# A change to a kernel

A Trainium2 kernel in raw Bass. Each change is traced through the code before it is run; then its result is given, and at the end why.

## The inputs

From the reference program:

~~~python
D_MODEL = 2048
BATCH = 1
SEQ = 256
DEPTH = 2
A_WIDTH = D_MODEL // 2
B_WIDTH = D_MODEL - A_WIDTH
A_GROUPS = 8
A_GROUP_DIM = A_WIDTH // A_GROUPS
CHUNK = 128
CONV_WIDTH = 3
ATTN_HEAD_DIM = 128
ATTN_HEADS = D_MODEL // ATTN_HEAD_DIM
DILATED_BRANCHES = ((128, 1), (512, 4), (2048, 16))
ATTN_BLOCK = 128
ROPE_THETA = 10000.0
FFN_DIM = 4 * D_MODEL
N_EVEN = (DEPTH + 1) // 2
N_ODD = DEPTH // 2
RMS_EPS = 1e-6
LN_EPS = 1e-5
ROPE_DIM = 64
Q_BLOCK = 128
NORM_EPS = 1e-6
NEG_INF = -1e30
DA_HEADS = 4
DA_QK_DIM = 64
DA_V_DIM = 128
DA_WIDTH = DA_HEADS * DA_V_DIM
DA_SUBLN_EPS = 1e-5
SW_HEADS = 16
SW_KV_HEADS = 2
SW_HEAD_DIM = 64
SW_WINDOW = 128
SW_WIDTH = SW_HEADS * SW_HEAD_DIM
SW_KV_WIDTH = SW_KV_HEADS * SW_HEAD_DIM
MLA_HEADS = 4
MLA_NOPE_DIM = 128
MLA_ROPE_DIM = 64
MLA_V_DIM = 128
MLA_Q_RANK = 512
MLA_KV_RANK = 512
MLA_WIDTH = MLA_HEADS * MLA_V_DIM
D_MIX = DA_WIDTH + SW_WIDTH + MLA_WIDTH
D_IN = 5952
_drawn_inputs = setup_inputs
def setup_inputs(seed=0):
    out = dict(first_inputs(seed))
    for name, value in second_inputs(seed + 1).items():
        if name != "x":
            out[name + "_2"] = value
    return out
def setup_inputs(seed=0):
    import zlib
    import numpy as np
    out = dict(_drawn_inputs(seed))
    spreads = {}
    factors = {'pre_norm_w_2': 3.189,
     'post_norm_w_2': 4.845,
     'diff_lambda_q1_2': 3.382,
     'diff_lambda_k1_2': 3.653,
     'diff_lambda_q2_2': 8.0,
     'diff_lambda_k2_2': 4.761,
     'diff_subln_w_2': 8.0,
     'sink_logits_2': 7.836,
     'mla_q_norm_w_2': 8.0,
     'mla_kv_norm_w_2': 8.0}
    for name, (base, spread) in spreads.items():
        noise = np.random.default_rng([zlib.crc32(name.encode()), seed]).standard_normal(out[name].shape)
        drawn = base * np.exp(spread * noise) if base else spread * noise
        out[name] = jnp.asarray(drawn.astype(out[name].dtype))
    for name, factor in factors.items():
        out[name] = (out[name] * factor).astype(out[name].dtype)
    return out
~~~

## The kernel

This version passes the check below. Parts that the changes do not touch are left out, as marked.

~~~python
import math
import numpy as np
import concourse.bass as bass
from concourse import mybir
from contextlib import ExitStack
F32 = mybir.dt.float32
F32R = mybir.dt.float32r
I32 = mybir.dt.int32
ACT = mybir.ActivationFunctionType
ALU = mybir.AluOpType
AXIS_X = mybir.AxisListType.X
P = 128
TOKENS = 256
TB = TOKENS // P
D = 2048
KB = D // P
UNITS = 16
LAYERS = 2
A_BLOCKS = 8
WIDE = 4 * P
KT_WIDE = UNITS // 4
HALF_CHUNKS = [(0, 2), (2, 4)]
WARM = 11
# ... lines 24 to 29 stand in the diff
N_QKV = 3 * HEADS
N_DA = 4 * DA_HEADS
N_KV = 4
N_SW = 2 * SW_BLOCKS
N_LATENT = 8
N_MLA = 2 * MLA_HEADS
N_LAYER2 = N_DA + N_KV + N_SW + N_LATENT + N_MLA + N_OUT
# ... lines 37 to 42 left out
C_LAYER2 = C_MLP1 + N_MLP
# ... lines 44 to 52 left out
LOADED = CHUNKS + AHEAD
# ... lines 54 to 58 left out
LATENT = 4
COLS = 3 * P
NORMS = 6
G_PRE = 0
# ... lines 63 to 73 left out
def build(nc, stream, x_t, x_rows, columns, gains_post, lambdas, w_spatial, b_spatial, positions, tables, out):
    ctx = ExitStack()
    with ctx:
        def sb(name, shape, dt=F32):
            return ctx.enter_context(nc.sbuf_tensor(name, shape, dt))
        sems = {}
        def sem(name):
            if name not in sems:
                sems[name] = ctx.enter_context(nc.semaphore(name))
# ... lines 83 to 90 stand in the diff
        with nc.sbuf_tensor("x_squares", [P, KB, TOKENS], F32) as x_squares, \
                nc.sbuf_tensor("x_in", [P, KB, TOKENS], F32) as x_in:
            pass
        inner = sb("inner", [P, KB, 2, TOKENS], F32R)
# ... lines 95 to 106 left out
        ident = consts[:, 0:P]
# ... lines 108 to 113 left out
        rope2 = sb("rope2", [P, 2, TOKENS])
        rope_s = sb("rope_s", [P, 2, TOKENS])
        y = sb("y", [P, 2, TOKENS])
        scaled = sb("scaled", [P, 2, TOKENS])
# ... lines 118 to 122 left out
        scale_pre = sb("scale_pre", [P, TOKENS])
        scale_lat = sb("scale_lat", [P, 2, TOKENS])
        swapped = sb("swapped", [P, TOKENS])
        turned = sb("turned", [P, TOKENS])
        q_t = sb("q_t", [P, TOKENS])
        k_t = sb("k_t", [P, TOKENS])
        v_t = sb("v_t", [P, TOKENS])
        v_four = sb("v_four", [P, TB, WIDE])
# ... lines 131 to 136 stand in the diff
        gate = sb("gate", [P, TOKENS])
        diff_gates = [gate[:, :], rope_q[:, 0, :]]
        tanh_g = sb("tanh_g", [P, TOKENS])
        prob = sb("prob", [P, 2, COLS])
        prob_t = sb("prob_t", [P, 2, COLS])
# ... lines 142 to 148 stand in the diff
            return small[:, 2 * bank:2 * bank + 2] if t is None else small[:, 2 * bank + t:2 * bank + t + 1]
        def denom(bank, t=None):
            return small[:, 4 + 2 * bank:6 + 2 * bank] if t is None else small[:, 4 + 2 * bank + t:5 + 2 * bank + t]
        def inverse(bank, t=None):
# ... lines 153 to 155 left out
        mean_of, root_of = small[:, 16:18], small[:, 18:20]
        av_moments, av_var, av_root = small[:, 20:24], small[:, 24:26], small[:, 26:28]
        post_sums = sums[:, 0:TB * GROUPS].rearrange("p (n g) -> p n g", n=TB)
        pre_sums = sums[:, 8:8 + TB * GROUPS].rearrange("p (n g) -> p n g", n=TB)
        post_part, post_mean, post_root = sums[:, 16:18], sums[:, 18:20], sums[:, 20:22]
# ... lines 161 to 166 stand in the diff
        score = [psum_bank(f"score{i}") for i in range(2)]
        head_out = psum_bank("head_out")
        extra = psum_bank("extra")
# ... lines 170 to 172 left out
        high_ready, low_ready = sem("high_ready"), sem("low_ready")
        product_done, summed = sem("product_done"), sem("summed")
# ... lines 175 to 178 left out
        def at(value):
            return max(value, 0)
        def rows(n):
            return slice(n * P, (n + 1) * P)
# ... lines 183 to 190 left out
        def _(sp):
            def load(c):
                sp.dma_start(raw[:, c % 4, :], stream[c]).then_inc(landed[c % 4], 16)
# ... lines 194 to 197 left out
            def load_input(i):
                blocks = slice(KT_WIDE * i, KT_WIDE * (i + 1))
                sp.dma_start(x_in[:, blocks, :], x_t[:, blocks, :]).then_inc(sem(f"x_landed_{i}"), 16)
# ... lines 201 to 232 left out
        def _(pe):
# ... lines 234 to 240 left out
            def product(c, s, x, units=UNITS, hooks=None, bank=None, freed=None, order=None, flip=False, first=True,
                        last=True):
                order = order or list(range(units))
                first_of[0] = None if flip or not first else order[0]
                def high_pass():
                    pe.wait_ge(high_ready, c + 1)
                    for kt in order:
                        if hooks and kt in hooks:
                            hooks[kt]()
                        mm = high_unit(s, kt, x, bank, flip and kt == order[-1])
                    return mm
                def low_pass():
                    pe.wait_ge(low_ready, c + 1)
                    for kt in order:
                        mm = low_unit(s, kt, x, not flip and last and kt == order[-1], flip and kt == order[0], bank)
                    return mm
                pe.wait_ge(summed, at(c - 3) if freed is None else freed)
                if flip:
                    low_pass()
                    mm = high_pass()
                else:
                    high_pass()
                    mm = low_pass()
                mm.then_inc(product_done, 1)
# ... lines 265 to 279 left out
            def wide_low(c, i, s, x, bank, units=range(KT_WIDE), low=None):
                pe.wait_ge(*(low or (low_ready, c + 1)))
                for a in units:
                    kt = KT_WIDE * i + a
                    for n in range(TB):
                        mm = nc.tensor.matmul(acc[bank + n][:, :], x[:, kt, 0, n * P:(n + 1) * P],
                                              w_low[:, s, a * WIDE:(a + 1) * WIDE], start=False, stop=(kt == KB - 1),
                                              skip_group_check=True)
# ... lines 288 to 372 left out
            def input_group(c, n, banks, out0):
# ... lines 374 to 386 left out
                one_half(c, 0, 1, xs, banks, ready=first(1), hooks={fourth: lambda: turn_rows(m, 3)}, low_last=False)\
                    .then_inc(product_done, 1)
                one_half(c + 1, 1, 1, xs, banks, ready=first(1), low_last=False,
                         hooks={4: lambda: turn_rows(m, 4), 8: lambda: turn_rows(m, 5)}).then_inc(product_done, 1)
# ... lines 391 to 398 left out
            def spread(r):
                pe.wait_ge(sem("root_ready"), r + 1)
                for n in range(TB):
                    mm = nc.tensor.transpose(extra[:, n * P:(n + 1) * P], root_of[:, n:n + 1].to_broadcast([P, P]), ident)
                mm.then_inc(sem("spread_done"), 1)
            def scores(u, bank, pairs, q_ready):
                q_ready()
                pe.wait_ge(sem("prob_t_ready"), at(u - 1))
# ... lines 407 to 410 left out
                mm.then_inc(sem("scores_done"), 1)
            def turn_prob(u, bank, count=1):
                pe.wait_ge(sem("prob_ready"), u + count)
# ... lines 414 to 426 stand in the diff
                    pe.wait_ge(sem("v_four_ready"), TB * four + TB)
                pe.wait_ge(sem(free), at(o))
# ... lines 429 to 434 left out
            def mlp_section(c0, split0, n, r, m, off, out0):
                def turn_up():
                    for half in range(TB):
                        pe.wait_ge(sem("up_squared"), TB * (m // 2) + half + 1)
# ... lines 439 to 465 left out
            for _ in range(WARM):
                nc.tensor.matmul(extra[:, 0:TOKENS], kr_pair[:, 0, 0:P], kr_pair[:, 1, :], start=True, stop=True,
                                 skip_group_check=True)
# ... lines 469 to 511 left out
            def dilated_scores(hd):
                def ready():
                    pe.wait_ge(sem("rotated"), 2 * hd + 2)
# ... lines 515 to 517 left out
            for i in range(HEADS // 4):
# ... lines 519 to 523 left out
                else:
                    pe.wait_ge(summed, c - 2)
# ... lines 526 to 547 left out
            out_section(C_OUT1, 2, 80, ((2, 3), (0, 1)), C_OUT1 - 2, 5 * FINAL_GROUPS, hooks={
                0: {2: lambda: dilated_weigh(hd - 1), 6: lambda: dilated_scores(hd)},
# ... lines 550 to 556 stand in the diff
                        pe.wait_ge(sem("rotated"), rot0 + 2 * hd + 2)
                    for j in range(2):
                        a = j * (P // 2)
                        scores(u0 + 2 * hd + j, j, [(q_t[a:a + P // 2, :], k_t[a:a + P // 2, :])], ready)
# ... lines 561 to 567 stand in the diff
                        pe.wait_ge(sem("scale_ready"), 5 + 3 * l)
                    for n in range(TB):
                        mm = nc.tensor.transpose(extra[:, rows(n)], head_rows[:, rows(n)], ident)
# ... lines 571 to 573 left out
                def diff_weigh(hd):
                    values = v_four[:, :, hd * P:(hd + 1) * P]
                    pe.wait_ge(sem("prob_t_ready"), u0 + 2 * hd + 2)
                    pe.wait_ge(sem("v_four_ready"), TB * (HEADS // 4 + 2 * l + 1))
                    pe.wait_ge(sem("out_read"), o0 + hd)
# ... lines 579 to 585 left out
                for hd in range(DA_HEADS):
                    for j in range(3):
# ... lines 588 to 599 left out
                            diff_scores(hd)
                        if j == 2 and hd > 0:
# ... lines 602 to 614 stand in the diff
                def window_weigh(b):
                    for j in range(2):
                        a = j * (P // 2)
                        weigh(u0 + 8 + 2 * b + j, j, vw_nat, source0 + DA_HEADS + b, part=(a, a + P // 2),
                              free="source_ready")
                def window(i, first):
                    for g in range(2):
                        b, c = 2 * i + g, c0 + N_DA + N_KV + 4 * i + 2 * g
                        lone = first and g == 0
                        product(c, 2 * g, xs)
                        product(c + 1, 2 * g + 1, xs, hooks={13: lambda: diff_out(DA_HEADS - 1)} if lone
                                else {14: lambda: window_turns(b - 1)})
# ... lines 627 to 633 stand in the diff
                window(0, True)
                for i in range(1, SW_BLOCKS // 2):
                    window(i, False)
                def latent_stat(k):
# ... lines 638 to 646 stand in the diff
                    if i == LATENT:
                        latent_stat(0)
                def latent_products(c, s, where, base, freed, hook=None):
                    pe.wait_ge(high_ready, c + 1)
                    pe.wait_ge(*freed)
                    pe.wait_ge(sem("latent_ready"), 2 * LATENT * (l + 1))
                    for m in range(len(where)):
                        for kt in range(LATENT):
                            w = w_high[:, s, (LATENT * m + kt) * P:(LATENT * m + kt + 1) * P]
                            for part in range(2):
                                nc.tensor.matmul(where[m], w, latent[:, base[m] + kt, part, :],
                                                 start=(m % 2 == 0 and kt == 0 and part == 0), stop=False,
                                                 skip_group_check=True)
                    if hook:
                        hook()
                    pe.wait_ge(low_ready, c + 1)
# ... lines 663 to 667 left out
                    mm.then_inc(product_done, 1)
                def halves(*banks):
                    return [acc[b][:, a:a + TOKENS] for b in banks for a in (0, TOKENS)]
                def latent_values(c, s, banks, hook):
                    pe.wait_ge(high_ready, c + 1)
# ... lines 673 to 677 left out
                    pe.wait_ge(low_ready, c + 1)
# ... lines 679 to 681 left out
                    mm.then_inc(product_done, 1)
# ... lines 683 to 685 left out
                            pe.wait_ge(sem("rotated"), rot0 + 19 + hd // 2)
# ... lines 687 to 714 left out
        def _(act):
# ... lines 716 to 719 left out
            def ahead(c, s, units=UNITS):
                high(c + AHEAD, (s + AHEAD) % 4, units)
# ... lines 722 to 725 left out
            def passage(m, c, last_sum, gain_read):
                def turn(k):
# ... lines 728 to 731 left out
                    for b in range(KT_WIDE):
                        kt = KT_WIDE * j + b
                        nc.scalar.activation(xs[:, kt, 0, rows(n)], turn_banks[k % 3][:, b * P:(b + 1) * P], ACT.Copy,
                                             scale=column(G_PRE + KB * (m + 1) + kt)).then_inc(sem("xs_high"), 1)
# ... lines 736 to 792 left out
                act.wait_ge(sem("source_ready"), src + 1)
# ... lines 794 to 832 left out
            def swap(rot, c, s, half, to=swapped, free=None):
                act.wait_ge(summed, c + 1)
                act.wait_ge(sem("rot_sin"), at(rot) if free is None else free)
                exchange(y[:, s % 2, :], half, to)
            def exchange(src, half, to=swapped):
                for a in range(0, P, half):
                    b = a + half if (a // half) % 2 == 0 else a - half
                    cp = nc.scalar.activation(to[a:a + half, :], src[b:b + half, :], ACT.Copy)
                cp.then_inc(sem("swapped_ready"), 1)
# ... lines 842 to 849 left out
            def copy_prob(u, bank, count=1):
# ... lines 851 to 860 stand in the diff
            def input_high(a, b):
                for kt in range(a, b):
                    nc.scalar.activation(xs[:, kt, 0, :], x_in[:, kt, :], ACT.Copy, scale=column(G_PRE + kt))\
                        .then_inc(sem("xs_high"), 1)
            def half_high(c, p):
                a, b = HALF_CHUNKS[p]
                act.wait_ge(landed[c] if p else sem(f"half_landed_{c}"), 16)
                nc.scalar.activation(w_high[:, c, a * WIDE:b * WIDE], raw[:, c, a * WIDE:b * WIDE], ACT.Copy)\
                    .then_inc(high_ready if p else sem("half_high"), 1)
# ... lines 870 to 885 left out
            def gelu_av(g):
                act.wait_ge(product_done, 4 * g + 4)
                act.wait_ge(sem("root_ready"), 1)
                for n in range(TB):
                    nc.scalar.activation(a_v[:, n, g * WIDE:(g + 1) * WIDE], acc[2 * g + n][:, :], ACT.Gelu_apprx_tanh,
                                         scale=root_of[:, n:n + 1]).then_inc(sem("av_copied"), 1)
# ... lines 892 to 902 left out
                        act.wait_ge(sem("source_ready"), at(2 * j))
# ... lines 904 to 925 left out
            def copy_four(i, banks, r, done, free):
                act.wait_ge(product_done, done)
                act.wait_ge(sem("root_ready"), r + 1)
                act.wait_ge(sem("head_done"), free)
# ... lines 930 to 962 left out
            head_high(hd)
# ... lines 964 to 970 stand in the diff
                    nc.scalar.activation(tanh_g[:, :], scaled[:, 1, :], ACT.Tanh, scale=0.5)\
# ... lines 972 to 980 left out
                ahead(c0 + 2, 2)
                ahead(c0 + 3, 3)
                copy_four(HEADS // 4 + 2 * l, (0, 1), 4 + 7 * l, c0 + 4, done0)
                for hd in range(DA_HEADS):
# ... lines 985 to 1012 stand in the diff
                        copy_prob(u0 + 8 + 2 * b + j, j)
                def window(i, first):
                    for g in range(2):
                        b, c = 2 * i + g, c0 + N_DA + N_KV + 4 * i + 2 * g
# ... lines 1017 to 1023 stand in the diff
                            window_copies(b - 1)
                        ahead(c + 1, 2 * g + 1)
                        gate_tanh(DA_HEADS + b)
                        if lone:
# ... lines 1028 to 1036 left out
                for i in range(N_LATENT):
# ... lines 1038 to 1041 left out
                    nc.scalar.activation(latent[:, i, 0, :], scaled[:, i % 2, :], ACT.Copy,
                                         scale=latent_gain(l, i)).then_inc(sem("latent_high"), 1)
                    if i % LATENT > 1:
                        act.wait_ge(sem("latent_added"), (2 * l + i // LATENT) * (LATENT - 1) + i % LATENT - 1)
                    elif i or l:
                        act.wait_ge(sem("latent_added"), (2 * l + i // LATENT) * (LATENT - 1))
                    nc.scalar.activation(latent_sq[:, i % 2, :], scaled[:, i % 2, :], ACT.Square)\
# ... lines 1049 to 1054 stand in the diff
                for pair in range(2):
                    act.wait_ge(product_done, c + 2)
                    act.wait_ge(sem("rot_sin"), rot0 + 18 + pair)
# ... lines 1058 to 1086 left out
        def _(pool):
            def root(r, used, count):
                pool.wait_ge(sem("mean_ready"), r + 1)
                pool.wait_ge(sem(used), count)
                nc.gpsimd.tensor_tensor(root_of, mean_of, minus_half[:, :], ALU.pow).then_inc(sem("root_ready"), 1)
# ... lines 1092 to 1134 left out
        def _(dve):
# ... lines 1136 to 1140 left out
            def ahead(c, s, units=UNITS):
                low(c + AHEAD, (s + AHEAD) % 4, units)
            def sum_halves(c, s, bank=None, count=1):
                dve.wait_ge(product_done, c + 1)
                V.tensor_reduce(y[:, s % 2, :],
                                acc[s if bank is None else bank][:, :].rearrange("p (a t) -> p t a", a=2),
                                AXIS_X, ALU.add)\
                    .then_inc(summed, count)
            def scale_by(to, c, s, scale, done):
                dve.wait_ge(summed, c + 1)
                V.tensor_tensor(to, y[:, s % 2, :], scale, ALU.mult).then_inc(sem(done), 1)
            def mean(r, count, eps, stat_sem, value):
                dve.wait_ge(sem(stat_sem), value)
                dve.wait_ge(sem("root_ready"), at(r))
# ... lines 1155 to 1242 left out
                dve.wait_ge(sem("root_ready"), r)
# ... lines 1244 to 1283 left out
                dve.wait_ge(sem("root_ready"), r + 1)
                for n in range(TB):
                    V.tensor_scalar(v_four[:, n, :], acc[2 - off + n][:, :], root_of[:, n:n + 1], 0.0, ALU.mult, ALU.max)\
                        .then_inc(*((summed, KT_WIDE) if n else (sem("source_ready"), KT_WIDE)))
# ... lines 1288 to 1300 left out
                            .then_inc(sem("source_ready"), 1)
# ... lines 1302 to 1349 left out
            def rotate_cos(c, s, table):
                dve.wait_ge(summed, c + 1)
                V.tensor_tensor(scaled[:, 0, :], y[:, s % 2, :], table[:, 0, :], ALU.mult).then_inc(sem("rot_cos"), 1)
            def rotate(rot, cos, table, to, free):
                dve.wait_ge(sem("swapped_ready"), rot + 1)
                V.tensor_tensor(turned[:, :], swapped[:, :], table[:, 1, :], ALU.mult).then_inc(sem("rot_sin"), 1)
                dve.wait_ge(sem("rot_sin"), rot + 1)
                dve.wait_ge(sem("rot_cos"), cos + 1)
                free()
                V.tensor_tensor(to[:, :], scaled[:, 0, :], turned[:, :], ALU.add).then_inc(sem("rotated"), 1)
            def mask_max(u, bank, mask, scale, neg_sink=None):
                dve.wait_ge(sem("scores_done"), u + 1)
# ... lines 1362 to 1467 left out
                V.tensor_tensor(source[:, 0, :], scaled[:, 0, :], q_t[:, :], ALU.mult).then_inc(sem("source_ready"), 1)
# ... lines 1469 to 1479 left out
                V.tensor_tensor(source[:, 1, :], k_t[:, :], turned[:, :], ALU.mult).then_inc(sem("source_ready"), 1)
# ... lines 1481 to 1549 left out
            for i in range(HEADS // 4):
# ... lines 1551 to 1562 left out
                for g in range(4):
                    hd, cq, s = 4 * i + g, c + 4 + 2 * g, 2 * g % 4
                    def free():
                        dve.wait_ge(sem("scores_done"), hd)
# ... lines 1567 to 1597 left out
            link(V.tensor_scalar(rope2[:, 1, :], rope2[:, 1, :], column(SIGN), None, ALU.mult))
            dve.wait_ge(sem("sinks_ready"), 1)
            dve.wait_ge(sem("gains_ready"), 1)
# ... lines 1601 to 1607 stand in the diff
                def gate_in(c, s, g):
                    if g:
                        dve.wait_ge(sem("tanh_ready"), gate0 + g)
                    scale_by(scaled[:, 1, :], c, s, scale_pre[:, :], "gate_scaled")
                def gate_out(g, to=gate[:, :], used=0):
                    dve.wait_ge(sem("tanh_ready"), gate0 + g + 1)
                    dve.wait_ge(sem("source_ready"), 144 + gate0 + g - used)
                    V.scalar_tensor_tensor(out=to, in0=tanh_g[:, :], scalar=1.0, in1=scaled[:, 1, :],
                                           op0=ALU.add, op1=ALU.mult).then_inc(sem("gate_ready"), 1)
                def diff_finish(hd):
                    dve.wait_ge(sem("head_turned"), DA_HEADS * l + hd + 1)
                    dve.wait_ge(sem("gate_ready"), gate0 + hd + 1)
                    V.scalar_tensor_tensor(out=source[:, 0, :], in0=extra[:, 0:TOKENS], scalar=subln_gain[:, l:l + 1],
                                           in1=diff_gates[hd % 2], op0=ALU.mult, op1=ALU.mult)\
                        .then_inc(sem("source_ready"), 1)
                def finish(g, done, gate_of=gate[:, :]):
# ... lines 1624 to 1626 left out
                    V.scalar_tensor_tensor(out=source[:, 0, :], in0=head_out[:, 0:TOKENS], scalar=0.5, in1=gate_of,
                                           op0=ALU.mult, op1=ALU.mult).then_inc(sem("source_ready"), 1)
                def combine(hd):
                    u = u0 + 2 * hd
                    dve.wait_ge(sem("exp_ready"), 2 * u + 4)
                    V.reciprocal(small[:, 8:12], small[:, 4:8]).then_inc(sem("inverse_ready"), 2)
                    dve.wait_ge(sem("inverse_ready"), u + 2)
                    V.tensor_scalar(inverse(1), inverse(1), lam[:, l:l + 1], None, ALU.mult).then_inc(sem("lam_inverse"), 1)
                    dve.wait_ge(sem("lam_inverse"), DA_HEADS * l + hd + 1)
# ... lines 1636 to 1638 left out
                    dve.wait_ge(sem("second_scaled"), DA_HEADS * l + hd + 1)
# ... lines 1640 to 1643 left out
                def diff_mean(hd):
                    dve.wait_ge(sem("head_squared"), DA_HEADS * l + hd + 1)
                    dve.wait_ge(sem("root_ready"), r0 + 1 + hd)
                    V.tensor_scalar(mean_of, head_sums, 1.0 / P, SUBLN_EPS, ALU.mult, ALU.add)\
                        .then_inc(sem("mean_ready"), 1)
                def diff_scale(hd):
                    dve.wait_ge(sem("root_ready"), r0 + 2 + hd)
# ... lines 1651 to 1659 left out
                for hd in range(DA_HEADS):
                    c, s, p = c0 + 4 + 3 * hd, 3 * hd % 4, 3 * hd
                    def free():
                        dve.wait_ge(sem("scores_done"), u0 + 2 * hd)
# ... lines 1664 to 1669 stand in the diff
                        diff_gate_out(hd - 1)
                        combine(hd - 1)
# ... lines 1672 to 1677 left out
                    rotate_cos(c + 1, s + 1, rope_s)
                    if hd > 1:
                        diff_finish(hd - 2)
# ... lines 1681 to 1693 stand in the diff
                sum_halves(c, 0)
                rotate_cos(c, 0, rope_s)
                diff_mean(hd - 1)
                diff_gate_out(hd)
# ... lines 1698 to 1732 stand in the diff
                        gate_in(c + 1, 1, DA_HEADS + b)
                        if lone:
                            diff_finish(DA_HEADS - 1)
# ... lines 1736 to 1742 left out
                        for j in range(2):
                            normalise(u0 + 8 + 2 * b + j, j, sink=16 * l + 2 * b + j)
                        split_low(split0 + DA_HEADS + b - 1, DA_HEADS + b - 1, 0)
# ... lines 1746 to 1751 stand in the diff
                    if i > 1:
                        dve.wait_ge(sem("latent_squared"), N_LATENT * l + i - 1)
# ... lines 1754 to 1761 left out
                    V.scalar_tensor_tensor(out=latent[:, i, 1, :], in0=scaled[:, i % 2, :], scalar=latent_gain(l, i),
                                           in1=latent[:, i, 0, :], op0=ALU.mult, op1=ALU.subtract)\
# ... lines 1764 to 1769 stand in the diff
                        scale_out(5 + 3 * l, scale_lat[:, 0, :])
                        scaled_tables(rope2, rope_q, scale_lat[:, 0, :], "rope_q_scaled", l + 1)
# ... lines 1772 to 1777 left out
                def mla_gate_out(hd):
                    gate_out(12 + hd, mla_gates[hd % 2], int(hd > 0))
                def mla_ropes():
                    dve.wait_ge(sem("scores_done"), u0 + 24)
                    for pair in range(2):
                        dve.wait_ge(sem("swapped_ready"), rot0 + 19 + pair)
                        if pair:
                            dve.wait_ge(sem("rotated"), rot0 + 19)
                        V.tensor_tensor(turned[:, :], swapped[:, :], rope_q[:, 1, :], ALU.mult).then_inc(sem("rot_sin"), 1)
                        V.tensor_tensor(scaled[:, 0, :], acc[1][:, pair * TOKENS:(pair + 1) * TOKENS], rope_q[:, 0, :],
                                        ALU.mult).then_inc(summed if pair else sem("qr_cos"), 1)
                        dve.wait_ge(*((summed, c + 2) if pair else (sem("qr_cos"), l + 1)))
                        dve.wait_ge(sem("rot_sin"), rot0 + 19 + pair)
                        V.tensor_tensor(mla_qr[pair], scaled[:, 0, :], turned[:, :], ALU.add).then_inc(sem("rotated"), 1)
                def mla_nopes(k, first, banks):
                    dve.wait_ge(product_done, c + k + 1)
                    dve.wait_ge(sem("scores_done"), u0 + 24 + first)
# ... lines 1795 to 1803 left out
                    split_low(split0 + 12 + hd, 12 + hd, 0)
                c = c + N_LATENT
# ... lines 1806 to 1813 stand in the diff
                mla_nopes(2, 0, (2, 3))
# ... lines 1815 to 1845 left out
def weight_stream(w_in_ab, w_out_ab, w_qkv, w_o, w_up, w_down, w_in_2, w_uq_2, w_ukv_2, w_out_2):
    stream = np.zeros((LOADED, P, UNITS, P), np.float32)
    at = [0]
    def put(columns):
        stream[at[0]] = columns.reshape(UNITS, P, P).transpose(1, 0, 2)
        at[0] += 1
    def blocks(w, first, count=1, width=P):
        for i in range(count):
            put(w[:, first + width * i:first + width * (i + 1)])
    def wide(w, first):
        for i in range(4):
            rows = w[i * WIDE:(i + 1) * WIDE, first:first + WIDE].reshape(KT_WIDE, P, WIDE)
# ... lines 1858 to 1861 left out
    for first in range(width, 2 * width, WIDE):
# ... lines 1863 to 1881 left out
        for hd in range(4 * i, 4 * i + 4):
# ... lines 1883 to 1887 left out
    half = P // 2
    for layer in range(LAYERS):
        w = w_in_2[layer]
        wide(w, 1024)
        for hd in range(DA_HEADS):
# ... lines 1893 to 1902 stand in the diff
                                    w[:, first + half * (8 + b):first + half * (9 + b)]], 1))
        blocks(w, 4352, LATENT)
        blocks(w, 4864, LATENT)
# ... lines 1906 to 1915 left out
        stream[at[0]] = values.reshape(KT_WIDE, P, WIDE).transpose(1, 0, 2).reshape(P, UNITS, P)
# ... lines 1917 to 1946 left out
def shape_tables():
    t, s = np.arange(TOKENS)[:, None], np.arange(TOKENS)[None, :]
    back = t - s
    count = sum(((back >= 0) & (back % dilation == 0) & (back // dilation <= window // dilation)).astype(int)
# ... lines 1951 to 1956 left out
    half = P // 2
# ... lines 1958 to 1990 left out
~~~

## The check

Each version is built for the chip and then run in the instruction-level simulator with its race detector on. The run must end, and the outputs must be finite and agree with the reference within bounds. A version can fail by a data race, a semaphore race, a deadlock, NaN or inf, wrong values, a read of memory that it has not written, or a refusal by the build. The simulator fills memory that was never written with NaN and refuses most reads of bytes that still belong to an earlier tile.

## Change 1, to the kernel above

~~~diff
--- before.py
+++ after.py
@@ -24,6 +24,9 @@
 HEADS = 16
 FFN_QUARTERS = 4
 DA_HEADS, SW_BLOCKS, MLA_HEADS = 4, 8, 4
+V_AND_KEY = P + P // 2
+PIECES = [(0, 6), (6, 11), (11, 16)]
+PIECE_UNITS = [9, 8, 8]
 N_MIX0 = 5 * A_BLOCKS
 N_OUT = KB
 N_MLP = FFN_QUARTERS * 2 * KB
@@ -83,8 +86,8 @@
             return sems[name]
         with nc.sbuf_tensor("raw", [P, 4, UNITS * P], F32) as raw:
             pass
-        w_low = sb("w_low", [P, 4, UNITS * P], F32R)
-        w_high = sb("w_high", [P, 4, UNITS * P], F32R)
+        w_parts = sb("w_parts", [P, 2, 4, UNITS * P], F32R)
+        w_low, w_high = w_parts[:, 0], w_parts[:, 1]
         with nc.sbuf_tensor("input_blocks", [P, 3 * KB // 4, 2, TOKENS], F32), nc.sbuf_tensor("gain", [P, D], F32) as gain:
             pass
         xs = sb("xs", [P, KB, 2, TOKENS], F32R)
@@ -131,6 +134,7 @@
         v_nat = v_four[:, :, 0:P]
         kw_t = sb("kw_t", [P, TOKENS])
         vw_nat = sb("vw_nat", [P, TB, P])
+        key_rows = v_t
         kr_pair = sb("kr_pair", [P, 2, TOKENS])
         mla_q, mla_k = [q_t[:, :], v_t[:, :]], [k_t[:, :], rope_s[:, 0, :]]
         mla_qr = [kw_t[:, :], rope_s[:, 1, :]]
@@ -142,7 +146,7 @@
         conv_in = prob[:, 0, 0:TOKENS + 2]
         bn = prob[:, 1, 0:TB * 12].rearrange("p (n k f) -> p n k f", n=TB, k=2)
         lam_vectors = prob_t[:, :, 0:256]
-        small = sb("small", [P, 74])
+        small = sb("small", [P, 76])
         sums = sb("sums", [P, 28])
         minus_half = sb("minus_half", [P, TB])
         def neg_max(bank, t=None):
@@ -161,6 +165,7 @@
         pre_total, post_three, head_sums = sums[:, 22:24], sums[:, 24:26], sums[:, 26:28]
         lam_dot, lam_exp, lam = small[:, 28:32], small[:, 32:36], small[:, 36:38]
         subln_gain, neg_sinks, unused = small[:, 38:40], small[:, 40:72], small[:, 72:74]
+        pre_root = small[:, 74:76]
         def psum_bank(name):
             return ctx.enter_context(nc.psum_tensor(name, [P, 512], F32))
         acc = [psum_bank(f"acc{i}") for i in range(4)]
@@ -414,13 +419,26 @@
                 for lo, to in ((0, 0), (P, P), (2 * P, 2 * P)):
                     mm = nc.tensor.transpose(score[bank][:, to:to + P], prob[:, bank, lo:lo + P], ident)
                 mm.then_inc(sem("prob_turned"), count)
-            def turn_value(v, taken):
-                pe.wait_ge(sem("v_scaled"), v + 1)
-                pe.wait_ge(sem("source_ready"), taken)
+            def turn_key(l):
+                pe.wait_ge(sem("key_rows_ready"), 4 * (l + 1))
+                pe.wait_ge(sem("source_ready"), 144 + 16 * l + DA_HEADS)
                 for n in range(TB):
-                    mm = nc.tensor.transpose(extra[:, TOKENS + n * P:TOKENS + (n + 1) * P],
-                                             v_t[:, n * P:(n + 1) * P], ident)
-                mm.then_inc(sem("v_turned"), 1)
+                    mm = nc.tensor.transpose(extra[:, rows(n)], key_rows[:, rows(n)], ident)
+                mm.then_inc(sem("key_turned"), 1)
+            def value_and_key(c, s, piece):
+                pe.wait_ge(high_ready, c + 1)
+                pe.wait_ge(low_ready, c + 1)
+                first, end = PIECES[piece]
+                for kt in range(first, end):
+                    a = (kt - first) * V_AND_KEY
+                    for n in range(TB):
+                        nc.tensor.matmul(acc[1 + n][:, 0:2 * V_AND_KEY].rearrange("p (a f) -> p a f", a=2),
+                                         xs[:, kt, 0, rows(n)], w_parts[:, :, s, a:a + V_AND_KEY],
+                                         start=(kt == 0), stop=False, skip_group_check=True)
+                        mm = nc.tensor.matmul(acc[1 + n][:, 0:V_AND_KEY], xs[:, kt, 1, rows(n)],
+                                              w_high[:, s, a:a + V_AND_KEY], start=False, stop=(kt == KB - 1),
+                                              skip_group_check=True)
+                mm.then_inc(product_done, 1)
             def weigh(u, bank, values, o, four=None, part=(0, P), count=1, free="out_read"):
                 pe.wait_ge(sem("prob_t_ready"), u + count)
                 if four is not None:
@@ -550,7 +568,7 @@
                 1: {3: lambda: turn_prob(hd, hd % 2), 4: lambda: dilated_weigh(hd)}})
             mlp_section(C_MLP1, 96, 3, 3, 3, 0, 6 * FINAL_GROUPS)
             for l in range(LAYERS):
-                c0, u0, o0, v0, r0 = C_LAYER2 + N_LAYER2 * l, 16 + 28 * l, 16 + 4 * l, l, 4 + 7 * l
+                c0, u0, o0, r0 = C_LAYER2 + N_LAYER2 * l, 16 + 28 * l, 16 + 4 * l, 4 + 7 * l
                 rot0, source0 = 32 + 20 * l, 144 + 16 * l
                 def diff_scores(hd):
                     def ready():
@@ -561,7 +579,7 @@
                 def diff_out(hd):
                     pe.wait_ge(sem("out_read"), o0 + hd + 1)
                     if hd == DA_HEADS - 1:
-                        pe.wait_ge(sem("v_ready"), l + 1)
+                        pe.wait_ge(sem("v_ready"), TB * (l + 1))
                     if hd:
                         pe.wait_ge(sem("source_ready"), 144 + 16 * l + hd)
                     else:
@@ -602,13 +620,13 @@
                             diff_weigh(hd - 1)
                 c, hd = c0 + N_DA, DA_HEADS - 1
                 product(c, 0, xs)
-                product(c + 1, 1, xs)
+                pe.wait_ge(summed, c - 1)
+                value_and_key(c + 1, 1, 0)
+                value_and_key(c + 2, 2, 1)
                 diff_turns(hd)
                 diff_out(hd - 1)
-                product(c + 2, 2, xs, units=UNITS // 2, last=False)
+                value_and_key(c + 3, 3, 2)
                 diff_weigh(hd)
-                turn_value(v0, 144 + 16 * l + hd)
-                product(c + 3, 3, xs[:, UNITS // 2:], units=UNITS // 2, bank=2, first=False)
                 def window_turns(b):
                     for j in range(2):
                         turn_prob(u0 + 8 + 2 * b + j, j)
@@ -627,7 +645,7 @@
                         if not lone:
                             window_weigh(b - 1)
                         def ready():
-                            pe.wait_ge(sem("rotated"), rot0 + 11 + b)
+                            pe.wait_ge(sem("rotated"), rot0 + 10 + b)
                         for j in range(2):
                             a = j * (P // 2)
                             scores(u0 + 8 + 2 * b + j, j, [(q_t[a:a + P // 2, :], kw_t[a:a + P // 2, :])], ready)
@@ -638,9 +656,13 @@
                     pe.wait_ge(sem("latent_added"), (2 * l + k + 1) * (LATENT - 1))
                     pe.wait_ge(sem("scale_ready"), 5 + 3 * l + k)
                     column_sums(squares[:, 0:TOKENS], True, True).then_inc(sem("latent_counted"), 1)
+                def spread_latent():
+                    pe.wait_ge(sem("rotated"), rot0 + 18)
+                    spread(r0 + 5)
                 c = c0 + N_DA + N_KV + N_SW
                 for i in range(N_LATENT):
-                    hooks = {1: {14: lambda: window_turns(SW_BLOCKS - 1)}, LATENT + 2: {4: lambda: spread(r0 + 5)}}
+                    hooks = {1: {14: lambda: window_turns(SW_BLOCKS - 1)}, 2: {8: lambda: turn_key(l)},
+                             LATENT + 2: {4: spread_latent}}
                     product(c + i, i % 4, xs, hooks=hooks.get(i))
                     if i == 1:
                         window_weigh(SW_BLOCKS - 1)
@@ -851,10 +873,16 @@
                 act.wait_ge(sem("prob_turned"), u + count)
                 nc.scalar.activation(prob_t[:, bank, :], score[bank][:, 0:COLS], ACT.Copy)\
                     .then_inc(sem("prob_t_ready"), count)
-            def copy_value(v, to):
-                act.wait_ge(sem("v_turned"), v + 1)
-                nc.scalar.activation(to[:, :, :], extra[:, TOKENS:].rearrange("p (n f) -> p n f", n=TB), ACT.Copy)\
-                    .then_inc(sem("v_ready"), 1)
+            def value_and_key_rows(l, c):
+                act.wait_ge(sem("pre_root_kept"), l + 1)
+                for n in range(TB):
+                    act.wait_ge(summed, c + 2 + 2 * n)
+                    nc.scalar.activation(vw_nat[:, n, :], y[:, n, 0:P], ACT.Copy, scale=pre_root[:, n:n + 1])\
+                        .then_inc(sem("v_ready"), 1)
+                    for half in range(2):
+                        to = n * P + half * (P // 2)
+                        nc.scalar.activation(key_rows[:, to:to + P // 2], y[:, n, P:V_AND_KEY], ACT.Copy,
+                                             scale=pre_root[:, n:n + 1]).then_inc(sem("key_rows_ready"), 1)
             act.dma_start(col[:, :], columns).then_inc(sem("columns_landed"), 16)
             act.wait_ge(sem("half_set"), 1)
             nc.scalar.activation(squares[:, 0:TB], minus_half[:, :], ACT.Copy)
@@ -964,7 +992,7 @@
             out_section(C_OUT1, 2, ((2, 3), (0, 1)), 5 * FINAL_GROUPS, C_MLP1)
             mlp_section(C_MLP1, 80, 3, 6 * FINAL_GROUPS)
             for l in range(LAYERS):
-                c0, u0, o0, v0 = C_LAYER2 + N_LAYER2 * l, 16 + 28 * l, 16 + 16 * l, l
+                c0, u0 = C_LAYER2 + N_LAYER2 * l, 16 + 28 * l
                 rot0, gate0, src0, done0, r0 = 32 + 20 * l, 16 * l, 144 + 16 * l, 16 + 24 * l, 4 + 7 * l
                 def gate_tanh(g):
                     act.wait_ge(sem("gate_scaled"), gate0 + g + 1)
@@ -985,28 +1013,27 @@
                     c, s = c0 + 4 + 3 * hd, 3 * hd % 4
                     ahead(c, s)
                     swap(rot0 + 2 * hd, c, s, 32)
-                    ahead(c + 1, (s + 1) % 4)
+                    ahead(c + 1, (s + 1) % 4, PIECE_UNITS[0] if hd == DA_HEADS - 1 else UNITS)
                     if hd > 0:
                         diff_copy(hd - 1)
                     swap(rot0 + 2 * hd + 1, c + 1, s + 1, 32)
                     if hd > 1:
                         split_high(src0 + hd - 2, hd - 2, 0)
-                    ahead(c + 2, (s + 2) % 4, UNITS // 2 if hd == DA_HEADS - 1 else UNITS)
+                    ahead(c + 2, (s + 2) % 4, PIECE_UNITS[1] if hd == DA_HEADS - 1 else UNITS)
                     gate_tanh(hd)
                     if hd > 0:
                         diff_square(hd - 1)
                     for j in range(2):
                         exp_scores(u0 + 2 * hd + j, j)
                 c, hd = c0 + N_DA, DA_HEADS - 1
-                ahead(c, 0, UNITS // 2)
+                ahead(c, 0, PIECE_UNITS[2])
                 swap(rot0 + 8, c, 0, 32)
                 ahead(c + 1, 1)
                 diff_copy(hd)
                 split_high(src0 + hd - 1, hd - 1, 0)
                 ahead(c + 2, 2)
                 diff_square(hd)
-                copy_value(v0, vw_nat)
-                swap(rot0 + 9, c + 3, 2, 32)
+                value_and_key_rows(l, c)
                 ahead(c + 3, 3)
                 def window_copies(b):
                     for j in range(2):
@@ -1017,7 +1044,7 @@
                         lone = first and g == 0
                         if not lone:
                             ahead(c, 2 * g)
-                        swap(rot0 + 10 + b, c, 2 * g, 32)
+                        swap(rot0 + 9 + b, c, 2 * g, 32)
                         if lone:
                             ahead(c, 2 * g)
                         else:
@@ -1049,6 +1076,10 @@
                         .then_inc(sem("latent_squared"), 1)
                     if i == 1:
                         split_high(src0 + 11, 11, 0)
+                    if i == 2:
+                        act.wait_ge(sem("key_turned"), l + 1)
+                        act.wait_ge(sem("rot_sin"), rot0 + 17)
+                        exchange(extra[:, 0:TOKENS], 32)
                 c = c + N_LATENT
                 ahead(c, 0)
                 gate_tanh(12)
@@ -1601,7 +1632,7 @@
             out_section(C_OUT1, 2, ((2, 3), (0, 1)), 5 * FINAL_GROUPS, 3, C_MLP1)
             mlp_section(C_MLP1, 96, 60, 3, 3, 0, 6 * FINAL_GROUPS, 4)
             for l in range(LAYERS):
-                c0, u0, v0, r0 = C_LAYER2 + N_LAYER2 * l, 16 + 28 * l, l, 4 + 7 * l
+                c0, u0, r0 = C_LAYER2 + N_LAYER2 * l, 16 + 28 * l, 4 + 7 * l
                 rot0, gate0, split0, done0 = 32 + 20 * l, 16 * l, 160 + 16 * l, 16 + 24 * l
                 cos0 = 32 + 18 * l
                 four_chunks(c0, 4 + 3 * l, rope2, "rope2_scaled", l + 1, 2)
@@ -1664,6 +1695,9 @@
                     if hd:
                         sum_halves(c, s)
                         rotate_cos(c, s, rope_s)
+                    if hd == 1:
+                        dve.wait_ge(sem("root_ready"), r0 + 1)
+                        V.tensor_copy(pre_root, root_of).then_inc(sem("pre_root_kept"), 1)
                     if hd > 1:
                         diff_mean(hd - 2)
                     if hd > 0:
@@ -1681,13 +1715,13 @@
                     rotate(rot0 + 2 * hd + 1, cos0 + 2 * hd + 1, rope_s, k_t, free)
                     if hd == 0:
                         ahead(c, s)
-                    ahead(c + 1, (s + 1) % 4)
+                    ahead(c + 1, (s + 1) % 4, PIECE_UNITS[0] if hd == DA_HEADS - 1 else UNITS)
                     if hd > 1:
                         split_low(split0 + hd - 2, hd - 2, 0)
                     sum_halves(c + 2, (s + 2) % 4, bank=2 if p == 0 else None)
                     gate_in(c + 2, s, hd)
                     diff_maxima(hd)
-                    ahead(c + 2, (s + 2) % 4, UNITS // 2 if hd == DA_HEADS - 1 else UNITS)
+                    ahead(c + 2, (s + 2) % 4, PIECE_UNITS[1] if hd == DA_HEADS - 1 else UNITS)
                 c, hd = c0 + N_DA, DA_HEADS - 1
                 def all_scored():
                     dve.wait_ge(sem("scores_done"), u0)
@@ -1698,35 +1732,30 @@
                 combine(hd)
                 diff_scale(hd - 1)
                 rotate(rot0 + 8, cos0 + 8, rope_s, kw_t, all_scored)
-                ahead(c, 0, UNITS // 2)
-                sum_halves(c + 1, 1)
-                dve.wait_ge(sem("v_turned"), v0)
-                scale_by(v_t[:, :], c + 1, 1, scale_pre[:, :], "v_scaled")
+                ahead(c, 0, PIECE_UNITS[2])
                 diff_finish(hd - 1)
                 ahead(c + 1, 1)
                 split_low(split0 + hd - 1, hd - 1, 0)
                 ahead(c + 2, 2)
+                dve.wait_ge(product_done, c + 4)
+                for n in range(TB):
+                    V.tensor_reduce(y[:, n, 0:V_AND_KEY],
+                                    acc[1 + n][:, 0:2 * V_AND_KEY].rearrange("p (a f) -> p f a", a=2), AXIS_X, ALU.add)\
+                        .then_inc(summed, 1 + n)
                 diff_mean(hd)
-                sum_halves(c + 3, 2, count=2)
-                rotate_cos(c + 3, 2, rope_s)
                 diff_scale(hd)
-                dve.wait_ge(sem("swapped_ready"), rot0 + 10)
-                V.tensor_tensor(turned[:, :], swapped[:, :], rope_s[:, 1, :], ALU.mult).then_inc(sem("rot_sin"), 1)
-                dve.wait_ge(sem("rot_sin"), rot0 + 10)
-                dve.wait_ge(sem("rot_cos"), cos0 + 10)
-                for i, half in enumerate((slice(0, P // 2), slice(P // 2, P))):
-                    op = V.tensor_tensor(kr_pair[half, i, :], scaled[half, 0, :], turned[half, :], ALU.add)
-                op.then_inc(sem("rotated"), 1)
                 def window(i, first):
                     for g in range(2):
                         b, c = 2 * i + g, c0 + N_DA + N_KV + 4 * i + 2 * g
                         lone = first and g == 0
                         def free():
                             dve.wait_ge(sem("scores_done"), u0 + 8 + 2 * b)
+                        if lone:
+                            dve.wait_ge(sem("key_rows_ready"), 4 * (l + 1))
                         sum_halves(c, 2 * g)
                         rotate_cos(c, 2 * g, rope_s)
                         ahead(c - 1 if lone else c, 3 if lone else 2 * g)
-                        rotate(rot0 + 10 + b, cos0 + 10 + b, rope_s, q_t, free)
+                        rotate(rot0 + 9 + b, cos0 + 9 + b, rope_s, q_t, free)
                         if lone:
                             ahead(c, 2 * g)
                         sum_halves(c + 1, 2 * g + 1)
@@ -1746,6 +1775,17 @@
                 window(0, True)
                 for i in range(1, SW_BLOCKS // 2):
                     window(i, False)
+                def rotate_key():
+                    dve.wait_ge(sem("key_turned"), l + 1)
+                    dve.wait_ge(sem("scores_done"), u0 + 8 + 2 * SW_BLOCKS)
+                    V.tensor_tensor(q_t[:, :], extra[:, 0:TOKENS], rope2[:, 0, :], ALU.mult).then_inc(sem("rot_cos"), 1)
+                    dve.wait_ge(sem("swapped_ready"), rot0 + 18)
+                    V.tensor_tensor(turned[:, :], swapped[:, :], rope2[:, 1, :], ALU.mult).then_inc(sem("rot_sin"), 1)
+                    dve.wait_ge(sem("rot_sin"), rot0 + 18)
+                    dve.wait_ge(sem("rot_cos"), cos0 + 18)
+                    for i, half in enumerate((slice(0, P // 2), slice(P // 2, P))):
+                        op = V.tensor_tensor(kr_pair[half, i, :], q_t[half, :], turned[half, :], ALU.add)
+                    op.then_inc(sem("rotated"), 1)
                 c = c0 + N_DA + N_KV + N_SW
                 for i in range(N_LATENT):
                     sum_halves(c + i, i % 4)
@@ -1764,6 +1804,8 @@
                         .then_inc(sem("latent_ready"), 1)
                     if i == 1:
                         split_low(split0 + 11, 11, 0)
+                    if i == 2:
+                        rotate_key()
                     if i == LATENT:
                         mean(r0 + 5, LATENT * P, NORM_EPS, "latent_counted", 2 * l + 1)
                     if i == LATENT + 1:
@@ -1806,8 +1848,8 @@
                 dve.wait_ge(sem("latent_squared"), N_LATENT * (l + 1))
                 mla_gate_in(0, 0, 0)
                 mean(r0 + 6, LATENT * P, NORM_EPS, "latent_counted", 2 * l + 2)
+                mla_gate_out(0)
                 ahead(c, 0)
-                mla_gate_out(0)
                 mla_ropes()
                 scale_out(6 + 3 * l, scale_lat[:, 1, :])
                 ahead(c + 1, 1)
@@ -1893,10 +1935,11 @@
             for first in (0, 512, 1536):
                 blocks(w, first + P * hd)
         blocks(w, 3072)
-        blocks(w, 3200)
-        rope_key = np.concatenate([w[:, 5376:5440]] * 2, 1)
-        for rows in (rope_key[:D // 2], rope_key[D // 2:]):
-            put(np.concatenate([rows, np.zeros((D // 2, P), np.float32)]))
+        value_and_key = np.concatenate([w[:, 3200:3328], w[:, 5376:5440]], 1).reshape(KB, P, V_AND_KEY)
+        for first, end in PIECES:
+            rows = value_and_key[first:end].transpose(1, 0, 2).reshape(P, -1)
+            stream[at[0]].reshape(P, UNITS * P)[:, :rows.shape[1]] = rows
+            at[0] += 1
         for b in range(SW_BLOCKS):
             for first in (2048, 3328):
                 put(np.concatenate([w[:, first + half * b:first + half * (b + 1)],
~~~

### Trace

1. Hunks in the diff's order.
 - Constants: `V_AND_KEY` = 192, `PIECES`, `PIECE_UNITS`.
 - `w_low` and `w_high` become views of one `w_parts`.
 - `key_rows` is a new name for `v_t`; `small` grows from 74 to 76 columns, for `pre_root`.
 - PE: `turn_value` goes, `turn_key` and `value_and_key` come (banks acc[1], acc[2], extra; `key_turned`, `product_done`). `diff_out` waits for `v_ready` at TB*(l+1). Window rotation counts drop by one. `turn_key` runs at latent chunk 2, `spread_latent` at 6.
 - ACT: `value_and_key_rows` replaces `copy_value`; ahead units change; an `exchange` of extra comes at i == 2.
 - DVE: `pre_root` copy, two reduces, `rotate_key`; `mla_gate_out(0)` moves before `ahead(c, 0)`.
 - Host: three packed chunks replace the value chunk and two key chunks.

2. Does merging the weights move bytes? `raw` is freed before `w_low`, so the two share an address. `w_parts[:, 0]` is the first 4*2048 floats, as `w_low` was, and `w_parts[:, 1]` the next 32 KiB. The in-place relation of raw and low is kept. Only `small` grows, by 8 bytes.

3. Packing. Pieces hold 6, 5 and 5 blocks: 1152, 960 and 960 columns. Converted units are 9*128 = 1152, 1024 and 1024, so no unconverted column is read. With the printed slots, `ahead(c0+14)` makes chunk c0+17 (slot 1), `ahead(c0+15)` makes c0+18 (slot 2) and `ahead(c0+16, 0)` makes c0+19 (slot 3). These agree with `value_and_key(c + 1, 1, 0)`, `(c + 2, 2, 1)` and `(c + 3, 3, 2)`, where c = c0+16. The host's `transpose(1, 0, 2)` puts row p of block kt at the same place, and one block plus three pieces make N_KV = 4.

4. The matmul. The moving operand is [128, 2, 192] with a step of 8192 elements, partitions from dim 0 only, and 384 output columns, which fit one bank. At kt = 0 `start` is set only on the first matmul of each bank, writing columns 0..383. The second adds x_low*w_high to 0..191. The Trainium skill's PSUM page says a matmul without the first flag adds where the bit is set, and it is set there. The reduce over a gives high*low + low*high + high*high, which is the split product.

5. Are acc[1] and acc[2] free? Their last users are c0+13 and c0+14. `pe.wait_ge(summed, c - 1)` is c0+15, which the sum of c0+14 meets. Three increments take `product_done` to c+4, and DVE waits for c+4. The reduces raise `summed` to c+2, then c+4. Window chunk c0+21 waits for c0+18 before bank 1, after the first reduce. c0+22 waits for c0+19, reached only at c0+20, after the second.

6. y. Before y[:, 0] is overwritten, `rotate(rot0 + 8, ...)` has waited for ACT's swap and for `rot_cos`. y[:, 1] held the gate chunk, read by DVE itself. ACT waits for `summed` c+2 and c+4 before reading each half. The first window sum waits for `key_rows_ready` 4*(l+1), incremented by the last of ACT's reads. The columns read, 0..191, are exactly those reduced.

7. Is `pre_root` the right root? At hd == 1 DVE waits for `root_ready` r0+1 and copies. The next mean, `diff_mean(0)`, is issued at hd == 2, so Pool cannot replace `root_of` earlier. Token rows are partitions here, so a [P,1] scale per n is the right shape. `pre_root_kept` l+1 guards ACT's read.

8. The four-head tail on PE. Pieces 0 and 1 need conversions made inside hd = 3. `diff_turns(3)` needs `combine(3)`, which precedes the DVE waits on these pieces. Piece 2 needs DVE's `ahead(c, 0)`, which follows `rotate(rot0 + 8)`; that one's own waits need only `product(c, 0)`, scores and ACT's swap. `diff_finish(2)` needs `diff_out(2)`, issued before piece 2. No cycle appears. `diff_out(3)` waits for both vw_nat writes, and the first `window_weigh` follows it on PE.

9. Counts. Rotations: 8 for diff, 1 for kw_t, 8 for the window, giving rot0+17. The key exchange waits for `rot_sin` rot0+17 and makes `swapped_ready` rot0+18. `rotate_key` waits for that, and `rotated` reaches rot0+18. MLA continues at rot0+18 and +19. Cosines: 17, then the key makes cos0+18, matching 18 per layer. Window scores wait for rot0+10+b, the increment of query b.

10. `turn_key` needs `source_ready` 148+16l, the fourth `diff_finish`, which is the last read of extra. It also needs all key rows. `key_rows` (v_t) becomes an MLA query only after DVE has waited for `key_turned`. q_t as scratch is guarded by `scores_done` u0+24, all window scores. rope2 is unscaled, fitting a key already scaled by `pre_root`; the halves of `kr_pair` keep their partitions.

11. Can extra be overwritten while the key is read? `spread_latent` waits for `rotated` rot0+18, and DVE has by then waited for ACT's exchange. `column_sums` at chunk 4 has left-out lines. It waits for additions that include square 3, made by ACT after its exchange and fed by a DVE scale that follows `rotate_key` in the loop. Either target is ordered.

12. ACT's `exchange(extra[:, 0:TOKENS], 32)` and DVE's `V.tensor_tensor(q_t[:, :], extra[:, 0:TOKENS], ...)` both start from `key_turned`, and nothing orders one behind the other. The PSUM page says reads by these two engines in one bank and quadrant can collide on silicon. No write is involved, so the bytes have no data race. In `mla_ropes`, printed, `rot_sin` rises before DVE reads acc[1], and ACT's wait for pair 1 is on that same count; the next ACT lines are left out. Whether the check flags two reads is unsettled, so this stays a risk.

13. Does the exchange at i == 2 deadlock? PE issues `turn_key` inside chunk 2, whose product ACT already needs there. Square 2 waits for the first addition; the adder's line is left out. If that addition sat behind `rotate_key` it would block, but DVE's printed latent lines show no adder. The moved `mla_gate_out(0)` needs `tanh_ready`. Its gate input is issued earlier, and ACT's own ahead precedes the tanh without using DVE's chunk.

14. Weighing. Layout, counts, banks and buffer lifetimes close. The riskiest new access is the pair of unordered reads of extra; against writes it closes at `pe.wait_ge(sem("rotated"), rot0 + 18)`. If anything fails, that bank conflict would come first. The forecast is a pass.

Verdict before the run: it passes the check (chance of passing: 75 in 100).

### Result

The version failed with a data race.

~~~text
PsumBankConflict: PSUM bank conflict (core 0): DVE READ(extra) and the earlier Activation READ(extra) both use PSUM bank 7, partitions 0-31, and nothing orders them: the earlier instruction is Activation instruction #1127 and engine DVE is only synchronized with Activation instructions through #1124.
Prior Instruction I-20974 : ACT Activation out=[dt.float32@swapped_set+8192:[[256, 32], [1, 256]]] in=[dt.float32@extra_set:[[512, 32], [1, 256]], 0, 1, 0] func=ActivationFunctionType.Copy 
Current Instruction I-25978 : DVE TensorTensor wait:S[scores_done]>=40 out=[dt.float32@q_t_set:[[256, 128], [1, 256]]] in=[dt.float32@extra_set:[[512, 128], [1, 256]], dt.float32@rope2_set:[[512, 128], [1, 256]]] op=AluOpType.mult  update:S[rot_cos]++1
~~~

## Trying a fix

Step 12 found it: in layer 0, DVE's `q_t` multiply, at `scores_done` 40, reads `extra` (bank 7) unordered with Activation #1127, a copy of the exchange; DVE knows Activation only through #1124. The existing wait for `swapped_ready` at rot0+18 must precede that read.

~~~diff
--- before.py
+++ after.py
@@ -1779,6 +1779,6 @@
                     dve.wait_ge(sem("key_turned"), l + 1)
                     dve.wait_ge(sem("scores_done"), u0 + 8 + 2 * SW_BLOCKS)
+                    dve.wait_ge(sem("swapped_ready"), rot0 + 18)
                     V.tensor_tensor(q_t[:, :], extra[:, 0:TOKENS], rope2[:, 0, :], ALU.mult).then_inc(sem("rot_cos"), 1)
-                    dve.wait_ge(sem("swapped_ready"), rot0 + 18)
                     V.tensor_tensor(turned[:, :], swapped[:, :], rope2[:, 1, :], ALU.mult).then_inc(sem("rot_sin"), 1)
                     dve.wait_ge(sem("rot_sin"), rot0 + 18)
~~~

The last exchange copy raises `swapped_ready`, so the multiply now follows all of ACT's reads of `extra`. The exchange waits for `key_turned` and `rot_sin` rot0+17, never for the delayed multiply, so no cycle arises. No count or buffer changes. The remaining risk is a later fault that this conflict hid, such as an ordering in left-out latent or MLA lines; the printed counts close, so a pass is expected. Chance of passing: 87 in 100.

The patched version passed the check.

The run confirms that the reordered wait clears the conflict and that nothing it hid fails the check; the patched version was not run on a chip. The patch cures the fault with no new semaphore or count. It gives up only the overlap of the `q_t` multiply with ACT's exchange. Making the exchange wait for that multiply's `rot_cos` increment would be the other place to mend, and was not tried.

## Why change 1 failed

Two engines that touch one PSUM bank and quadrant must be ordered even when both only read. The rule comes from the PSUM page of the Trainium skill, which measured ScalarE-read with VectorE-read raising `PSUM_COLLISION` on 20 of 20 executes with overlapping streams, mostly with wrong data. Before the change the key's swap and its cosine multiply both read `y`, which lies in SBUF, so the rule did not apply.

The trace in hindsight. Step 12 found the exact pair and said that "nothing orders one behind the other", then left it as "a risk" because "Whether the check flags two reads is unsettled". The check's list of failures names "a data race" without saying whether two reads count, but the PSUM page already counted reads against reads. The step's appeal to `mla_ropes` leaned on passing code whose ACT lines after the `rot_sin` wait are left out. The printed body of `rotate_key` settled the order: the `swapped_ready` wait stood after the multiply, so no wait before it covered ACT's copies. The patched version moves that one wait and passes. Step 14 ranked the pair as what would fail first, yet forecast a pass; its statement that "banks" close was false for the bank of `extra`.

Step 14 also says this access closes against writes at `pe.wait_ge(sem("rotated"), rot0 + 18)`. That covers `spread` and what PE issues after it; the `column_sums` at chunk 4, whose target is not printed, rests on step 11's chain through square 3, whose adder line is not printed either.

To carry over. When a change makes two of TensorE, ScalarE and VectorE touch the same PSUM bank and quadrant, check that waits order one access after the completion of the other, directly or through another engine; two reads conflict as a read and a write do.
